# A change to a kernel

A Trainium2 kernel in Tile. Each change is traced through the code before it is run; then its result is given, and at the end why.

## The inputs

From the reference program:

~~~python
D_MODEL = 1024
BATCH = 1
SEQ = 256
DEPTH = 2
EPS = 1e-6
A_HEADS = 8
A_DHEAD = 64
A_QK = A_HEADS * 2 * A_DHEAD
A_V = A_HEADS * 2 * A_DHEAD
Q_BLOCK = 128
M_HEADS = 8
M_DQK = 64
M_DV = 128
M_QK = M_HEADS * M_DQK
M_V = M_HEADS * M_DV
CONV_K = 4
CHUNK = 64
F_BIAS_OFFSET = 3.0
D_FF = 2816
FFN_SCALE = 0.5
SPLIT_SIZES = [A_QK, A_QK, A_V, M_QK, M_QK, M_V, M_V, M_HEADS, M_HEADS, 2 * D_MODEL]
SPLIT_IDX = [int(v) for v in np.cumsum(SPLIT_SIZES)[:-1]]
C_IN = int(sum(SPLIT_SIZES))
kernel_name = "hybrid_diffattn_mlstm_macaron"
_drawn_inputs = setup_inputs
def setup_inputs(seed: int = 0) -> dict:
    key = jax.random.key(seed)
    ks = iter(jax.random.split(key, 32))
    L = DEPTH
    def nrm(shape, scale):
        return scale * jax.random.normal(next(ks), shape, jnp.float32)
    def gain(shape):
        return 1.0 + nrm(shape, 0.05)
    return {
        "x": nrm((BATCH, SEQ, D_MODEL), 1.0),
        "ffn1_norm_pre": gain((L, D_MODEL)),
        "ffn1_w_gu": nrm((L, D_MODEL, 2 * D_FF), D_MODEL ** -0.5),
        "ffn1_w_down": nrm((L, D_FF, D_MODEL), D_FF ** -0.5),
        "ffn1_norm_post": gain((L, D_MODEL)),
        "mix_norm_pre": gain((L, D_MODEL)),
        "w_in": nrm((L, D_MODEL, C_IN), D_MODEL ** -0.5),
        "attn_lam_q1": nrm((L, A_DHEAD), 0.1),
        "attn_lam_k1": nrm((L, A_DHEAD), 0.1),
        "attn_lam_q2": nrm((L, A_DHEAD), 0.1),
        "attn_lam_k2": nrm((L, A_DHEAD), 0.1),
        "attn_norm_w": gain((L, 2 * A_DHEAD)),
        "conv_w": nrm((L, CONV_K, 2 * M_QK), CONV_K ** -0.5),
        "conv_b": nrm((L, 2 * M_QK), 0.02),
        "igate_b": nrm((L, M_HEADS), 0.1),
        "fgate_b": F_BIAS_OFFSET + nrm((L, M_HEADS), 0.5),
        "mlstm_norm_w": gain((L, M_HEADS, M_DV)),
        "w_proj_a": nrm((L, A_V, D_MODEL), A_V ** -0.5),
        "w_proj_m": nrm((L, M_V, D_MODEL), M_V ** -0.5),
        "gate_b": nrm((L, 2 * D_MODEL), 0.01),
        "w_out": nrm((L, D_MODEL, D_MODEL), D_MODEL ** -0.5),
        "mix_norm_post": gain((L, D_MODEL)),
        "ffn2_norm_pre": gain((L, D_MODEL)),
        "ffn2_w_gu": nrm((L, D_MODEL, 2 * D_FF), D_MODEL ** -0.5),
        "ffn2_w_down": nrm((L, D_FF, D_MODEL), D_FF ** -0.5),
        "ffn2_norm_post": gain((L, D_MODEL)),
    }
def setup_inputs(seed=0):
    import zlib
    import numpy as np
    out = dict(_drawn_inputs(seed))
    spreads = {}
    factors = {'attn_lam_q2': 3.45, 'conv_b': 3.218, 'igate_b': 64.0, 'gate_b': 8.0}
    for name, (base, spread) in spreads.items():
        noise = np.random.default_rng([zlib.crc32(name.encode()), seed]).standard_normal(out[name].shape)
        drawn = base * np.exp(spread * noise) if base else spread * noise
        out[name] = __import__('jax').numpy.asarray(drawn.astype(out[name].dtype))
    for name, factor in factors.items():
        out[name] = (out[name] * factor).astype(out[name].dtype)
    return out
~~~

## The kernel

This version passes the check below. Parts that the changes do not touch are left out, as marked.

~~~python
import heapq
import math
from contextlib import ExitStack
import concourse.bass as bass
import concourse.tile as tile
from concourse import mybir
from concourse.masks import make_identity
from concourse._compat import with_exitstack
F32 = mybir.dt.float32
F32R = mybir.dt.float32r
BF16 = mybir.dt.bfloat16
AF = mybir.ActivationFunctionType
ALU = mybir.AluOpType
AX = mybir.AxisListType
P = 128
D = 1024
KD = D // P
T = 2
FF = 2816
FC = 256
NCH = FF // FC
H = 8
EPS = 1e-6
NEG = -1e30
AHEAD = 4
RAW_BUFS = 5
W_BUFS = 8
MM_NS = 216
TR_NS = 107
ATT_STEP0 = 7000
ATT_STEP1 = 5000
REC_STEP = 3500
COLS = 49
class WeightStream:
    def __init__(self, nc, raw, hi, lo):
        self.nc, self.raw, self.hi, self.lo = nc, raw, hi, lo
        self.specs, self.index, self.done, self.next = [], {}, {}, 0
    def add(self, key, src, dims):
        self.index[key] = len(self.specs)
        self.specs.append((src, dims))
    def _emit(self, i):
# ... lines 42 to 47 left out
        raw = self.raw.tile([P, D], F32, tag="raw", name=f"raw{i}")
# ... lines 49 to 51 left out
        hi = self.hi.tile([P, D], F32R, tag="whi", name=f"whi{i}")
        lo = self.lo.tile([P, D], F32R, tag="wlo", name=f"wlo{i}")
# ... lines 54 to 56 left out
    def load_to(self, n):
        while self.next < min(n, len(self.specs)):
            self._emit(self.next)
            self.next += 1
    def get(self, key):
        i = self.index[key]
        self.load_to(i + AHEAD + 1)
        return self.done[i]
class Flow:
    def __init__(self):
        self.now, self.heap, self.count = 0, [], 0
    def spawn(self, gen, wait):
        task = [False]
        self._push(wait, gen, task)
        return task
    def _push(self, wait, gen, task):
        heapq.heappush(self.heap, (self.now + wait, self.count, gen, task))
        self.count += 1
    def step(self):
        ready, _, gen, task = heapq.heappop(self.heap)
        self.now = max(self.now, ready)
        try:
            cost, wait = next(gen)
        except StopIteration:
            task[0] = True
            return
        self.now += cost
        self._push(wait, gen, task)
    def ran(self, n):
        self.now += MM_NS * n
        while self.heap and self.heap[0][0] <= self.now:
            self.step()
    def need(self, *tasks):
        while not all(t[0] for t in tasks):
            self.step()
@with_exitstack
def kernel_body(ctx: ExitStack, tc: tile.TileContext, I, out):
    nc = tc.nc
    x_in = I["x"]
    L = I["w_in"].shape[0]
    ctx.enter_context(tc.manual_schedule(engines={mybir.EngineType.PE}))
    flow = Flow()
    const = ctx.enter_context(tc.tile_pool(name="const", bufs=1))
    big = ctx.enter_context(tc.tile_pool(name="big", bufs=13))
    xtp = ctx.enter_context(tc.tile_pool(name="xtp", bufs=1))
    raw_pool = ctx.enter_context(tc.tile_pool(name="raw", bufs=RAW_BUFS))
    hi_pool = ctx.enter_context(tc.tile_pool(name="whi", bufs=W_BUFS))
    lo_pool = ctx.enter_context(tc.tile_pool(name="wlo", bufs=W_BUFS))
    w4 = ctx.enter_context(tc.tile_pool(name="w4", bufs=5))
    wb = ctx.enter_context(tc.tile_pool(name="wb", bufs=2))
    w2 = ctx.enter_context(tc.tile_pool(name="w2", bufs=4))
    w1 = ctx.enter_context(tc.tile_pool(name="w1", bufs=6))
    sm = ctx.enter_context(tc.tile_pool(name="sm", bufs=3))
    acc = ctx.enter_context(tc.tile_pool(name="acc", bufs=2, space=bass.MemoryType.PSUM))
    mm = ctx.enter_context(tc.tile_pool(name="mm", bufs=2, space=bass.MemoryType.PSUM))
    tr = ctx.enter_context(tc.tile_pool(name="tr", bufs=2, space=bass.MemoryType.PSUM))
    def bt(nm, dt=F32, n=D):
        return big.tile([P, n], dt, tag="big", name=nm)
    W = WeightStream(nc, raw_pool, hi_pool, lo_pool)
    def add_ffn(l, n):
        gu, dn = I[f"ffn{n}_w_gu"][l], I[f"ffn{n}_w_down"][l]
        guv = gu.rearrange("(k p) (g f) -> p k g f", p=P, g=2)
        for c in range(NCH):
            for kp in range(KD // 2):
                src = [(guv[:, 2 * kp + j, :, c * FC:(c + 1) * FC], (j,)) for j in range(2)]
                W.add((l, n, "gu", c, kp), src, (2, 2, FC))
            for k in range(2 * c - 2, 2 * c if c < NCH - 1 else 2 * NCH):
                if k >= 0:
                    W.add((l, n, "dn", k), [(dn[k * P:(k + 1) * P, :], ())], (D,))
    C0 = dict(q=0, k=1024, v=2048, mq=3072, mk=3584, mv=4096, mo=5120, gate=6144, gl=6160)
    CHUNKS = [("q", 0), ("k", 0), ("va", 0), ("vg", 0), ("q", 1), ("k", 1), ("v", 1), ("mq", 0), ("mk", 0),
              ("mv", 0), ("mv", 1), ("mo", 0), ("mo", 1)]
    GLC = [("gl", 0), ("gl", 1), ("gl", 2), ("gl", 3)]
    SHAPES = {"va": (4, 256), "vg": (3, 272)}
    def add_chunk(l, c):
        w = I["w_in"][l].rearrange("(k p) c -> p k c", p=P)
        nk, n = SHAPES.get(c[0], (2, 512))
        for k in range(0, KD, nk):
            kk = min(nk, KD - k)
            ks = slice(k, k + kk)
            if c[0] == "vg":
                src = [(w[:, ks, 2304:2560], (slice(None), slice(0, 256))),
                       (w[:, ks, 6144:6160], (slice(None), slice(256, 272)))]
            else:
# ... lines 141 to 143 left out
    def add_proj(l, n):
        for k in range(KD):
            W.add((l, n, k), [(I[n][l, k * P:(k + 1) * P, :], ())], (D,))
# ... lines 147 to 156 left out
    x = const.tile([P, T, D], F32, name="x")
    first_row = const.tile([KD, P], F32, name="first_row")
    for hh in range(2):
# ... lines 160 to 166 left out
    ident = const.tile([P, P], F32, name="ident")
    make_identity(nc, ident)
    nhalf = const.tile([P, 16], F32, name="nhalf")
    nc.gpsimd.memset(nhalf, -0.5)
    qmask = const.tile([P, P], F32, name="qmask")
# ... lines 172 to 174 left out
    smask = const.tile([P, P], F32, name="smask")
# ... lines 176 to 178 left out
    econst = const.tile([P, 16], F32, name="econst")
    nc.gpsimd.memset(econst, math.e)
    ones_h = const.tile([H, 256], F32, name="ones_h")
    nc.gpsimd.memset(ones_h, 1.0)
    cols = const.tile([P, L * COLS], F32, name="cols")
    lamn = const.tile([P, L], F32, name="lamn")
    gbias = const.tile([P, L, 2 * H], F32, name="gbias")
    def small_operands():
        rows = sm.tile([L * COLS, P], F32, tag="rows", name="rows", bufs=1)
        lamv = w2.tile([P, L, 4, 64], F32, tag="w2", name="lamv")
# ... lines 189 to 199 left out
        pc = tr.tile([P, 512], F32, tag="tr", name="pcols")
        nc.tensor.transpose(out=pc[:, :L * COLS], in_=rows, identity=ident[:L * COLS, :L * COLS])
        nc.vector.tensor_copy(cols, pc[:, :L * COLS])
        for l in range(L):
# ... lines 204 to 206 left out
            dots = sm.tile([P, 2], F32, tag="dots", name=f"dots{l}", bufs=2)
            prod = w1.tile([P, 2, 64], F32, tag="w1", name=f"prod{l}")
# ... lines 209 to 211 left out
            ex = sm.tile([P, 2], F32, tag="dots", name=f"lamexp{l}", bufs=2)
# ... lines 213 to 216 left out
    def row(ap, nm):
        b = wb.tile([P, D], F32, tag="wb", name=nm)
        nc.sync.dma_start(out=b, in_=ap.partition_broadcast(P))
        return b
    def split_out(dst_h, dst_l, src):
        nc.scalar.copy(dst_h, src)
        nc.vector.tensor_tensor(dst_l, src, dst_h.bitcast(F32), op=ALU.subtract)
    def scaled_split_out(dst_h, dst_l, src, w):
        nc.scalar.activation(dst_h, src, AF.Copy, scale=w)
        nc.vector.scalar_tensor_tensor(dst_l, src, w, dst_h.bitcast(F32), op0=ALU.mult, op1=ALU.subtract)
    def new_xT(t, nm):
        return tuple(xtp.tile([P, KD, P], F32R, tag=f"xT{p}{t}", name=f"{nm}{p}{t}") for p in "hl")
    def transposes(src, g, nm):
        pt = tr.tile([P, 4, P], F32, tag="tr", name=f"{nm}p{g}")
        for j in range(4):
            k = 4 * g + j
            nc.tensor.transpose(out=pt[:, j, :], in_=src[:, k * P:(k + 1) * P], identity=ident)
        return pt
    def transposed(src, xT, nm):
        for g in range(2):
            pt = transposes(src, g, nm)
            split_out(xT[0][:, 4 * g:4 * g + 4, :], xT[1][:, 4 * g:4 * g + 4, :], pt)
            yield 4 * TR_NS, 300
    def squares(src, scale, nm, halves):
        ss = sm.tile([P, 2], F32, tag="ss", name=f"{nm}_ss")
        for hh in halves:
            junk = w2.tile([P, 512], BF16, tag="junk", name=f"{nm}_j{hh}", bufs=2)
            nc.scalar.activation(junk, src[:, 512 * hh:512 * hh + 512], AF.Square, scale=scale,
                                 accum_out=ss[:, hh:hh + 1])
        return ss
    def rsqrt(dst, ss, eps, nm):
        v = sm.tile([P, 1], F32, tag="rv", name=f"{nm}_v")
        nc.gpsimd.tensor_scalar(v, ss[:, 0:1], ss[:, 1:2], eps, op0=ALU.add, op1=ALU.add)
        nc.gpsimd.tensor_tensor(dst, v, nhalf[:, 0:1], op=ALU.pow)
    def inverse_rms(t, rt, nm):
        ss = squares(x[:, t, :], 1.0 / 32.0, nm, range(2))
        rsqrt(rt[:, t:t + 1], ss, EPS, nm)
    class Sublayer:
        def __init__(self, i, post, pre):
            self.post_row, self.pre_row = post, pre
            self.nm = f"s{i + 1}"
        def begin(self):
            self.post = self.pre = None
            if self.pre_row is not None:
                self.rt = sm.tile([P, T], F32, tag="rt", name=f"{self.nm}rt", bufs=2)
                self.xT, self.tasks = [None] * T, [None] * T
        def load(self):
            self.post = row(self.post_row, f"{self.nm}post")
            if self.pre_row is not None:
                self.pre = row(self.pre_row, f"{self.nm}pre")
        def prepare(self, t):
            if self.pre is not None:
                self.xp = w4.tile([P, D], F32, tag="w4", name=f"{self.nm}xp{t}")
                for hh in range(2):
                    s = slice(512 * hh, 512 * hh + 512)
                    nc.vector.tensor_tensor(self.xp[:, s], x[:, t, s], self.pre[:, s], op=ALU.mult)
            self.yw = w4.tile([P, D], F32, tag="w4", name=f"{self.nm}yw{t}")
            self.xw = w4.tile([P, D], F32, tag="w4", name=f"{self.nm}xw{t}") if self.pre is not None else None
            self.ss = sm.tile([P, 2], F32, tag="ss", name=f"{self.nm}ss{t}")
        def half(self, t, y, hh, scale):
            s = slice(512 * hh, 512 * hh + 512)
            junk = w2.tile([P, 512], BF16, tag="junk", name=f"{self.nm}_j{t}{hh}", bufs=2)
            nc.scalar.activation(junk, y[:, s], AF.Square, scale=scale, accum_out=self.ss[:, hh:hh + 1])
            nc.vector.tensor_tensor(self.yw[:, s], y[:, s], self.post[:, s], op=ALU.mult)
            if self.pre is not None:
                nc.vector.tensor_tensor(self.xw[:, s], self.yw[:, s], self.pre[:, s], op=ALU.mult)
        def finish(self, t):
            r = sm.tile([P, 1], F32, tag="rr", name=f"{self.nm}r{t}")
            rsqrt(r, self.ss, 4.0 * EPS, f"{self.nm}y{t}")
            hs = [slice(512 * hh, 512 * hh + 512) for hh in range(2)]
            if self.pre is not None:
                for s in hs:
                    nc.vector.scalar_tensor_tensor(self.xw[:, s], self.xw[:, s], r, self.xp[:, s],
                                                   op0=ALU.mult, op1=ALU.add)
                self.xT[t] = new_xT(t, f"{self.nm}xT")
                self.tasks[t] = flow.spawn(transposed(self.xw, self.xT[t], f"{self.nm}xT{t}"), 2200)
            for s in hs:
                nc.vector.scalar_tensor_tensor(x[:, t, s], self.yw[:, s], r, x[:, t, s], op0=ALU.mult, op1=ALU.add)
                if self.pre is None:
                    nc.sync.dma_start(out=out[0, t * P:(t + 1) * P, s], in_=x[:, t, s])
            if self.pre is not None:
                inverse_rms(t, self.rt, f"{self.nm}n{t}")
    def mm3(ps, s, w, first, last):
        sh, sl = s
        wh, wl = w
        nc.tensor.matmul(ps, lhsT=sh, rhs=wh, start=first, stop=False)
        nc.tensor.matmul(ps, lhsT=sh, rhs=wl, start=False, stop=False)
        nc.tensor.matmul(ps, lhsT=sl, rhs=wh, start=False, stop=last)
        flow.ran(3)
    def dense(y, s, w, first, last, halves=(0, 1)):
        for hh in halves:
            c = slice(512 * hh, 512 * hh + 512)
            mm3(y[:, c], s, (w[0][:, c], w[1][:, c]), first, last)
    def dense_tail(ys, n, ks, operand, weights, prepare, half, finish):
        for t in range(T):
            prepare(t)
            for hh in range(2):
                for k in ks:
                    dense(ys[t], operand(t, k), weights(k), k == 0, k == n - 1, (hh,))
                half(t, ys[t], hh)
            finish(t)
    def ffn(l, n, sub_in, so):
        ys = [acc.tile([P, D], F32, tag="acc", name=f"y{l}{n}_{t}") for t in range(T)]
        hT = {}
        tasks = {}
        def hidden(c, t, hh):
            pt = tr.tile([P, 2, P], F32, tag="tr", name=f"hp{l}{n}_{c}_{t}")
            for j in range(2):
                nc.tensor.transpose(out=pt[:, j, :], in_=hh[:, j * P:(j + 1) * P], identity=ident)
            split_out(hT[c][0][:, t], hT[c][1][:, t], pt)
            yield 2 * TR_NS, 0
        def gu(c):
            for t in range(T):
                if c == 0:
                    flow.need(sub_in.tasks[t])
                xh, xl = sub_in.xT[t]
                rt = sub_in.rt[:, t:t + 1]
                ps = mm.tile([P, 512], F32, tag="mm", name=f"gu{l}{n}_{c}_{t}")
                for k in range(KD):
                    w = [p[:, k % 2].rearrange("p g f -> p (g f)") for p in W.get((l, n, "gu", c, k // 2))]
                    mm3(ps, (xh[:, k, :], xl[:, k, :]), w, k == 0, k == KD - 1)
                if t == 0:
                    hT[c] = [big.tile([P, T, 2, P], F32R, tag="big", name=f"hT{p}{l}{n}_{c}") for p in "hl"]
                sg = w1.tile([P, FC], F32, tag="w1", name=f"sg{l}{n}_{c}_{t}")
                nc.scalar.activation(sg, ps[:, 0:FC], AF.Silu, scale=rt)
                hh = w1.tile([P, FC], F32, tag="w1", name=f"hh{l}{n}_{c}_{t}")
                nc.vector.scalar_tensor_tensor(hh, ps[:, FC:], rt, sg, op0=ALU.mult, op1=ALU.mult)
                tasks[c, t] = flow.spawn(hidden(c, t, hh), 1700)
        def operand(t, k):
            c, j = divmod(k, 2)
            flow.need(tasks[c, t])
            return hT[c][0][:, t, j, :], hT[c][1][:, t, j, :]
        def weights(k):
            return W.get((l, n, "dn", k))
        for c in range(NCH):
            gu(c)
            if 1 <= c < NCH - 1:
                for k in (2 * c - 2, 2 * c - 1):
                    for t in range(T):
                        dense(ys[t], operand(t, k), weights(k), k == 0, False)
            if c == 0:
                so.load()
        dense_tail(ys, 2 * NCH, range(2 * NCH - 4, 2 * NCH), operand, weights, so.prepare,
                   lambda t, y, hh: so.half(t, y, hh, 1.0 / 16.0), so.finish)
    def mix(l, sub_in, so):
        cb = l * COLS
        rt = sub_in.rt
        rq = sm.tile([P, T], F32, tag="rq", name=f"rq{l}", bufs=2)
        rh = sm.tile([P, T], F32, tag="rh", name=f"rh{l}", bufs=2)
        def chunk(c, handle):
            nk, n = SHAPES.get(c[0], (2, 512))
            for t in range(T):
                if c == CHUNKS[0]:
                    flow.need(sub_in.tasks[t])
                    nc.vector.tensor_scalar_mul(rq[:, t:t + 1], rt[:, t:t + 1], 0.125)
                    nc.vector.tensor_scalar_mul(rh[:, t:t + 1], rt[:, t:t + 1], 0.5)
                xh, xl = sub_in.xT[t]
                ps = mm.tile([P, 512], F32, tag="mm", name=f"in{l}_{c[0]}{c[1]}_{t}")
                for k in range(KD):
                    w = [p[:, k % nk] for p in W.get((l, "in", c, k // nk))]
                    mm3(ps[:, :n], (xh[:, k, :], xl[:, k, :]), w, k == 0, k == KD - 1)
                handle(t, ps)
        def proj(n, sT, tasks):
            ys = [acc.tile([P, D], F32, tag="acc", name=f"{n}{l}_{t}") for t in range(T)]
            def operand(t, k):
                flow.need(*tasks[t])
                return sT(t, k)
            def weights(k):
                return W.get((l, n, k))
            for t in range(T):
                for k in range(KD // 2):
                    dense(ys[t], operand(t, k), weights(k), k == 0, False)
            return ys, KD, range(KD // 2, KD), operand, weights
        qT, kT, v, qk, mv, hm, mo, sel = ({} for _ in range(8))
        yaT, ymT = {}, {}
        joins = {}
        tasks = {}
        def to_T(dst, scale, g, nm):
            dst[g] = bt(f"{nm}T{l}_{g}").rearrange("p (h q) -> p h q", h=4)
            def turn(t, s):
                pt = tr.tile([P, 4, P], F32, tag="tr", name=f"{nm}p{l}_{g}_{t}")
                for j in range(4):
                    nc.tensor.transpose(out=pt[:, j, :], in_=s[:, j * P:(j + 1) * P], identity=ident)
                nc.vector.tensor_copy(dst[g][:, :, t * P:(t + 1) * P], pt)
                yield 4 * TR_NS, 600
            def handle(t, ps):
                s = w2.tile([P, 512], F32, tag="w2", name=f"{nm}{l}_{g}_{t}")
                nc.scalar.activation(s, ps, AF.Copy, scale=scale[:, t:t + 1])
                tasks[nm, g, t] = flow.spawn(turn(t, s), 1200)
            return handle
        gsb = sm.tile([P, T, 2 * H], F32, tag="gsb", name=f"gsb{l}", bufs=1)
        nMh = sm.tile([H, 384], F32R, tag="nMh", name=f"nMh{l}", bufs=1)
        nMl = sm.tile([H, 384], F32R, tag="nMl", name=f"nMl{l}", bufs=1)
        gtok = sm.tile([P, T, H], F32, tag="gtok", name=f"gtok{l}", bufs=1)
        em = sm.tile([P, T, H], F32, tag="em", name=f"em{l}", bufs=1)
        def gates():
            def s16(nm):
                return sm.tile([P, T, H], F32, tag="s16", name=f"{nm}{l}", bufs=8)
# ... lines 415 to 430 left out
            gp = tr.tile([P, 512], F32, tag="tr", name=f"gp{l}")
# ... lines 432 to 434 left out
            gT = w2.tile([H, 512], F32, tag="w2", name=f"gT{l}")
            F, g, M, m = (w1.tile([H, 256], F32, tag="w1", name=f"{n}{l}") for n in ("Fc", "gg", "Mx", "mt"))
# ... lines 437 to 445 left out
            sel[0] = sm.tile([H, H], F32R, tag="sel", name=f"sel{l}", bufs=1)
            nc.vector.tensor_copy(sel[0], ident[0:H, 0:H])
            yield 4 * TR_NS, 6000
            gp2 = tr.tile([P, 512], F32, tag="tr", name=f"gp2{l}")
# ... lines 450 to 457 left out
            yield 4 * TR_NS, 1000
        def v0(half):
            def handle(t, ps):
                dst = v[0][:, t, 2 * half:2 * half + 2, :].rearrange("p h d -> p (h d)")
                nc.scalar.activation(dst, ps[:, 0:256], AF.Copy, scale=rt[:, t:t + 1])
                if half:
                    nc.vector.scalar_tensor_tensor(gsb[:, t, :], ps[:, 256:272], rt[:, t:t + 1], gbias[:, l, :],
                                                   op0=ALU.mult, op1=ALU.add)
            return handle
        def v1(t, ps):
            nc.scalar.activation(v[1][:, t].rearrange("p h d -> p (h d)"), ps, AF.Copy, scale=rt[:, t:t + 1])
        def group_norm(src, g, mul, eps, nm):
            sq = w4.tile([P, T, 4, P], F32, tag="w4", name=f"{nm}sq{l}_{g}")
            nc.scalar.activation(sq, src, AF.Square)
            ss = sm.tile([P, 8], F32, tag="ss8", name=f"{nm}ss{l}_{g}")
            nc.vector.reduce_sum(ss, sq.rearrange("p t h v -> p (t h) v"), axis=AX.X)
            nc.vector.tensor_scalar(ss, ss, mul, eps, op0=ALU.mult, op1=ALU.add)
            r = sm.tile([P, 8], F32, tag="rr8", name=f"{nm}r{l}_{g}")
            nc.gpsimd.tensor_tensor(r, ss, nhalf[:, :8], op=ALU.pow)
            nc.vector.tensor_tensor(src, src, r.rearrange("p (t h) -> p t h", t=T).unsqueeze(3).broadcast_to([P, T, 4, P]),
                                    op=ALU.mult)
        def join(key, n, then, wait):
            joins[key] = joins.get(key, 0) + 1
            if joins[key] == n:
                tasks[key] = flow.spawn(then, wait)
        def attend(h, o):
            g, hh = divmod(h, 4)
            nm = f"{l}_{h}"
            q, k, va = qT[g], kT[g], v[g]
            S = acc.tile([P, 2, 512], F32, tag="acc", name=f"S{nm}")
            for mp in range(2):
                r = slice(64 * mp, 64 * mp + 64)
                nc.tensor.matmul(S[:, mp, 0:2 * P], lhsT=q[r, hh, P:2 * P], rhs=k[r, hh, :], start=True, stop=True)
            for mp in range(2):
                r = slice(64 * mp, 64 * mp + 64)
                nc.tensor.matmul(S[:, mp, 2 * P:3 * P], lhsT=q[r, hh, 0:P], rhs=k[r, hh, 0:P], start=True, stop=True)
            d1 = S[:, :, 0:2 * P]
            d0 = S[:, :, 2 * P:3 * P]
            dg = S[:, :, P:3 * P].rearrange("p m (b k) -> p m b k", b=2)
            nc.vector.tensor_tensor(dg, dg, qmask.unsqueeze(1).unsqueeze(1).broadcast_to([P, 2, 2, P]), op=ALU.add)
            nmx = sm.tile([P, T, 2], F32, tag="nmx", name=f"nmx{nm}")
            nc.vector.tensor_reduce(nmx[:, 1, :], d1, axis=AX.X, op=ALU.max, negate=True)
            nc.vector.tensor_reduce(nmx[:, 0, :], d0, axis=AX.X, op=ALU.max, negate=True)
            p1 = w2.tile([P, 2, 2 * P], F32, tag="w2", name=f"p1{nm}")
            p0 = w1.tile([P, 2, P], F32, tag="w1", name=f"p0{nm}")
            sums = sm.tile([P, T, 2], F32, tag="sums", name=f"sums{nm}")
            for mp in range(2):
                nc.scalar.activation(p1[:, mp, :], d1[:, mp, :], AF.Exp, bias=nmx[:, 1, mp:mp + 1],
                                     accum_out=sums[:, 1, mp:mp + 1])
                nc.scalar.activation(p0[:, mp, :], d0[:, mp, :], AF.Exp, bias=nmx[:, 0, mp:mp + 1],
                                     accum_out=sums[:, 0, mp:mp + 1])
            rec = sm.tile([P, T, 2], F32, tag="rec", name=f"rec{nm}")
            nc.vector.reciprocal(rec, sums)
            ratio = sm.tile([P, T], F32, tag="ratio", name=f"ratio{nm}")
            nc.vector.scalar_tensor_tensor(ratio, sums[:, :, 0], lamn[:, l:l + 1], rec[:, :, 1],
                                           op0=ALU.mult, op1=ALU.mult)
            a = w1.tile([P, 3, P], F32, tag="w1", name=f"a{nm}")
            nc.vector.scalar_tensor_tensor(a[:, 0, :], p0[:, 1, :], ratio[:, 0:1], p0[:, 0, :],
                                           op0=ALU.mult, op1=ALU.add)
            nc.vector.scalar_tensor_tensor(a[:, 1:3, :].rearrange("p b k -> p (b k)"), p1[:, 1, :],
                                           ratio[:, 1:2], p1[:, 0, :], op0=ALU.mult, op1=ALU.add)
            yield 1280, 7500
            pt = tr.tile([P, 3, P], F32, tag="tr", name=f"apt{nm}")
            for j in range(3):
                nc.tensor.transpose(out=pt[:, j, :], in_=a[:, j, :], identity=ident)
            aT = w1.tile([P, 3, P], F32, tag="w1", name=f"aT{nm}")
            nc.scalar.copy(aT, pt)
            yield 3 * TR_NS, 1800
            po = tr.tile([P, T, P], F32, tag="tr", name=f"po{nm}")
            nc.tensor.matmul(po[:, 0, :], lhsT=aT[:, 0, :], rhs=va[:, 0, hh, :], start=True, stop=True)
            nc.tensor.matmul(po[:, 1, :], lhsT=aT[:, 1, :], rhs=va[:, 0, hh, :], start=True, stop=False)
            nc.tensor.matmul(po[:, 1, :], lhsT=aT[:, 2, :], rhs=va[:, 1, hh, :], start=False, stop=True)
            nc.vector.tensor_tensor(o[:, :, hh, :], po, rec[:, :, 0:1].broadcast_to([P, T, P]), op=ALU.mult)
            join(("ya", g), 4, attended(g, o), 0)
            yield 640, 0
        def attended(g, o):
            group_norm(o, g, 1.0 / P, EPS, "on")
            yield 0, 6000
            yaT[g] = tuple(bt(f"ya{p}{l}_{g}", F32R).rearrange("p (t h q) -> p t h q", t=T, h=4) for p in "hl")
            for t in range(T):
                pt = tr.tile([P, 4, P], F32, tag="tr", name=f"ypt{l}_{g}_{t}")
                for j in range(4):
                    nc.tensor.transpose(out=pt[:, j, :], in_=o[:, t, j, :], identity=ident)
                yh, yl = (z[:, t].rearrange("p h q -> p (h q)") for z in yaT[g])
                scaled_split_out(yh, yl, pt.rearrange("p h q -> p (h q)"), cols[:, cb + 40:cb + 41])
                yield 4 * TR_NS, 0
        def conv(c, base):
            s = w4.tile([P, T, 512], F32, tag="w4", name=f"{c[0]}{l}")
            def turn():
                for jp in range(2):
                    pt = tr.tile([P, 2, T * P], F32, tag="tr", name=f"{c[0]}p{l}_{jp}")
# ... lines 549 to 555 left out
                    for j in range(2):
                        i = base + 2 * jp + j
                        w = [cols[:, cb + 8 * n + i:cb + 8 * n + i + 1] for n in range(4)]
                        bias = cols[:, cb + 32 + i:cb + 33 + i]
                        y = w1.tile([P, T * P], F32, tag="w1", name=f"cv{l}_{i}")
                        nc.scalar.activation(y, pt[:, j, :], AF.Identity, scale=w[3], bias=bias)
                        for n in (2, 1, 0):
                            o = 3 - n
                            nc.vector.scalar_tensor_tensor(y[:, o:], pt[:, j, :T * P - o], w[n], y[:, o:],
                                                           op0=ALU.mult, op1=ALU.add)
                        th = w1.tile([P, T * P], F32, tag="w1", name=f"ct{l}_{i}")
                        nc.scalar.activation(th, y, AF.Tanh, scale=0.5)
                        nc.vector.scalar_tensor_tensor(qk[jp][:, base // 2 + j, :], th, 1.0, y, op0=ALU.add, op1=ALU.mult)
                    yield 4 * TR_NS, 3500
            def handle(t, ps):
                nc.scalar.activation(s[:, t, :], ps, AF.Copy, scale=rt[:, t:t + 1])
                if t == 1:
                    tasks[c[0]] = flow.spawn(turn(), 1500)
            chunk(c, handle)
        def to_mv(g):
            mv[g] = bt(f"mv{l}_{g}", n=T * 4 * (P + 1)).rearrange("p (t h v) -> p t h v", t=T, h=4)
            nc.gpsimd.memset(mv[g][:, :, :, P:], 1.0)
            def handle(t, ps):
                nc.scalar.activation(mv[g][:, t, :, 0:P], ps.rearrange("p (h d) -> p h d", h=4), AF.Copy,
                                     scale=rt[:, t:t + 1])
            return handle
        def recur(h):
            g, hh = divmod(h, 4)
            nm = f"{l}_{h}"
            z = acc.tile([P, 2, 512], F32, tag="acc", name=f"z{nm}")
            A, S = z[:, 0, :], z[:, 1, :]
            nc.tensor.matmul(A[:, 0:384], lhsT=sel[0][:, h:h + 1].broadcast_to([H, P]), rhs=nMh, start=True, stop=False)
            nc.tensor.matmul(A[:, 0:384], lhsT=sel[0][:, h:h + 1].broadcast_to([H, P]), rhs=nMl, start=False, stop=True)
            r = slice(64 * (h % 2), 64 * (h % 2) + 64)
            qc, kc = qk[g][r, hh // 2, :], qk[g][r, 2 + hh // 2, :]
            nc.tensor.matmul(S[:, 0:256], lhsT=kc[:, 0:P], rhs=qc, start=True, stop=True)
            nc.tensor.matmul(S[:, 256:384], lhsT=kc[:, P:], rhs=qc[:, P:], start=True, stop=True)
            dg = A.rearrange("p (a b) -> p a b", a=2)[:, :, 0:P]
            nc.vector.tensor_tensor(dg, dg, smask.unsqueeze(1).broadcast_to([P, 2, P]), op=ALU.add)
            p = w1.tile([P, 384], F32, tag="w1", name=f"mp{nm}")
            nc.scalar.activation(p[:, 0:256], A[:, 0:256], AF.Exp, bias=gtok[:, 0, h:h + 1])
            nc.scalar.activation(p[:, 256:384], A[:, 256:384], AF.Exp, bias=gtok[:, 1, h:h + 1])
            ps = w1.tile([P, 384], F32, tag="w1", name=f"mps{nm}")
            nc.vector.tensor_tensor(ps, S[:, 0:384], p, op=ALU.mult)
            yield 960, 4500
            m = mv[g]
            num = tr.tile([P, T, 256], F32, tag="tr", name=f"num{nm}")
            e = P + 1
            nc.tensor.matmul(num[:, 0, 0:e], lhsT=ps[:, 0:P], rhs=m[:, 0, hh, :], start=True, stop=True)
            nc.tensor.matmul(num[:, 1, 0:e], lhsT=ps[:, P:2 * P], rhs=m[:, 0, hh, :], start=True, stop=False)
            nc.tensor.matmul(num[:, 1, 0:e], lhsT=ps[:, 2 * P:], rhs=m[:, 1, hh, :], start=False, stop=True)
            dn = sm.tile([P, T], F32, tag="dn", name=f"dn{nm}")
            nc.vector.tensor_tensor(dn, num[:, :, P], em[:, :, h], op=ALU.max)
            nc.vector.scalar_tensor_tensor(dn, num[:, :, P], -1.0, dn, op0=ALU.mult, op1=ALU.max)
            rc = sm.tile([P, T], F32, tag="rc", name=f"rc{nm}")
            nc.vector.reciprocal(rc, dn)
            if g not in hm:
                hm[g] = bt(f"hm{l}_{g}").rearrange("p (t h v) -> p t h v", t=T, h=4)
            nc.vector.tensor_tensor(hm[g][:, :, hh, :], num[:, :, 0:P], rc.unsqueeze(2).broadcast_to([P, T, P]),
                                    op=ALU.mult)
            join(("hm", g), 4, normed(g), 0)
            yield 640, 0
        def normed(g):
            group_norm(hm[g], g, 4.0 / P, 4.0 * EPS, "hn")
            join(("ym", g), 2, gated(g), 5000)
            yield 0, 0
        def gated(g):
# ... lines 623 to 627 left out
            for t in range(T):
                pt = tr.tile([P, 4, P], F32, tag="tr", name=f"mpt{l}_{g}_{t}")
# ... lines 630 to 635 left out
        def to_mo(g):
            mo[g] = bt(f"mo{l}_{g}").rearrange("p (t h v) -> p t h v", t=T, h=4)
            def handle(t, ps):
                nc.scalar.activation(mo[g][:, t].rearrange("p h d -> p (h d)"), ps, AF.Tanh, scale=rh[:, t:t + 1])
                if t == 1:
                    join(("ym", g), 2, gated(g), 1000)
            return handle
        def spread(first, heads, start, step):
            for i, h in enumerate(heads):
                flow.spawn(first(h), start + step * i)
        def need_joined(key):
            while key not in tasks:
                flow.step()
            flow.need(tasks[key])
# ... lines 650 to 656 left out
        o0 = w4.tile([P, T, 4, P], F32, tag="w4", name=f"o{l}_0")
# ... lines 658 to 663 left out
        o1 = w4.tile([P, T, 4, P], F32, tag="w4", name=f"o{l}_1")
# ... lines 665 to 668 left out
        need_joined(("ya", 1))
        flow.need(tasks["gates"], tasks["mq"], tasks["mk"])
        spread(recur, range(0, 4), 500, REC_STEP)
        chunk(("mv", 1), to_mv(1))
# ... lines 673 to 676 left out
        def gate_row(i):
            b = w2.tile([P, 512], F32, tag="gb", name=f"gb{l}_{i}", bufs=2)
            nc.sync.dma_start(out=b, in_=I["gate_b"][l, 512 * i:512 * i + 512].partition_broadcast(P))
            return b
        gb = [gate_row(0), gate_row(1)]
        ma, gm = {}, {}
        def to_ma(t, y, hh):
            s = slice(512 * hh, 512 * hh + 512)
            nc.scalar.copy(ma[t][:, s], y[:, s])
        def ma_tile(t):
            ma[t] = bt(f"ma{l}_{t}")
        dense_tail(*proj("w_proj_a", lambda t, k: tuple(z[:, t, k % 4, :] for z in yaT[k // 4]), [(), ()]),
                   ma_tile, to_ma, lambda t: None)
        def to_gate(i):
            s = slice(512 * (i % 2), 512 * (i % 2) + 512)
            def handle(t, ps):
                z = w2.tile([P, 512], F32, tag="w2", name=f"gz{l}_{i}_{t}")
                nc.vector.scalar_tensor_tensor(z, ps, rt[:, t:t + 1], gb[i], op0=ALU.mult, op1=ALU.add)
                if i < 2:
                    nc.scalar.activation(z, z, AF.Tanh, scale=0.5)
                    nc.vector.scalar_tensor_tensor(ma[t][:, s], z, 1.0, ma[t][:, s], op0=ALU.add, op1=ALU.mult)
                else:
                    if i == 2:
                        gm[t] = bt(f"gm{l}_{t}")
                    nc.scalar.activation(gm[t][:, s], z, AF.Tanh, scale=0.5)
            return handle
        for i in range(4):
            chunk(("gl", i), to_gate(i))
# ... lines 705 to 707 left out
        need_joined(("ym", 1))
        mT, merged, u = [None] * T, [[None], [None]], {}
        def u_tile(t):
            u[t] = w4.tile([P, D], F32, tag="w4", name=f"mu{l}_{t}")
        def merge(t, y, hh):
            s = slice(512 * hh, 512 * hh + 512)
            nc.vector.scalar_tensor_tensor(u[t][:, s], gm[t][:, s], 1.0, y[:, s], op0=ALU.add, op1=ALU.mult)
            nc.vector.tensor_tensor(u[t][:, s], u[t][:, s], ma[t][:, s], op=ALU.add)
        def merge_done(t):
            mT[t] = new_xT(t, f"mT{l}")
            merged[t][0] = flow.spawn(transposed(u[t], mT[t], f"mT{l}_{t}"), 1700)
        dense_tail(*proj("w_proj_m", lambda t, k: tuple(z[:, t, k % 4, :] for z in ymT[k // 4]), [(), ()]),
                   u_tile, merge, merge_done)
        dense_tail(*proj("w_out", lambda t, k: tuple(z[:, k, :] for z in mT[t]), merged),
                   so.prepare, lambda t, y, hh: so.half(t, y, hh, 1.0 / 32.0), so.finish)
    norms = (("ffn1_norm_pre", "ffn1_norm_post"), ("mix_norm_pre", "mix_norm_post"),
             ("ffn2_norm_pre", "ffn2_norm_post"))
    order = [(l, n) for l in range(L) for n in range(3)]
    subs = []
    for i, (l, n) in enumerate(order):
        after = order[i + 1] if i + 1 < len(order) else None
        subs.append(Sublayer(i, I[norms[n][1]][l], I[norms[after[1]][0]][after[0]] if after else None))
    sub = Sublayer(-1, None, I["ffn1_norm_pre"][0])
    sub.begin()
    first_cols = const.tile([P, KD], F32, name="first_cols")
    def first(t):
        if t == 0:
            pc = tr.tile([P, 512], F32, tag="tr", name="pfirst")
            nc.tensor.transpose(out=pc[:, :KD], in_=first_row, identity=ident[:KD, :KD])
            nc.vector.tensor_copy(first_cols, pc[:, :KD])
        for g in range(2):
            pt = transposes(x[:, t, :], g, f"x0T{t}")
            for j in range(4):
                k = 4 * g + j
                scaled_split_out(sub.xT[t][0][:, k, :], sub.xT[t][1][:, k, :], pt[:, j, :], first_cols[:, k:k + 1])
            yield 4 * TR_NS, 500
    for t in range(T):
        sub.xT[t] = new_xT(t, "x0T")
        sub.tasks[t] = flow.spawn(first(t), 0 if t == 0 else 4000)
# ... lines 747 to 757 left out
_INS = ["x", "ffn1_norm_pre", "ffn1_w_gu", "ffn1_w_down", "ffn1_norm_post", "mix_norm_pre", "w_in",
# ... lines 759 to 761 left out
_OUTS = [((1, 256, 1024), "float32")]
def kernel(**inputs):
# ... lines 764 to 770 left out
    for name in _INS:
        a = _np.ascontiguousarray(inputs[name])
        arrays[f"in_{name}_dram"] = a
        args[name] = nc.dram_tensor(f"in_{name}_dram", a.shape, _mybir.dt.from_np(a.dtype), kind="ExternalInput").ap()
    shape, dtype = _OUTS[0]
    out = nc.dram_tensor("out_0_dram", shape, _mybir.dt.from_np(_np.dtype(dtype)), kind="ExternalOutput").ap()
# ... lines 777 to 781 left out
~~~

## The check

Each version is built for the chip and then run in the instruction-level simulator with its race detector on. The run must end, and the outputs must be finite and agree with the reference within bounds. A version can fail by a data race, a semaphore race, a deadlock, NaN or inf, wrong values, a read of memory that it has not written, or a refusal by the build. The simulator fills memory that was never written with NaN and refuses most reads of bytes that still belong to an earlier tile. Tile gives a tile its slot at its first write; tiles of one tag take their slots in the order in which the code first writes them, while other ready work may be reordered; a deadlock over slots is found when the kernel is built. The race detector takes semaphore waits and drains, with what follows from them, as order. Queue order serves between TensorE's matmuls and transposes, except in the row-tile case below; on another engine it does not order a compute instruction's write after an earlier compute instruction's read, whatever the distance. It also counts as data races, when nothing orders them, two engines on one PSUM bank and 32-partition quadrant, reads included; two matmuls from different row tiles of one tiling mode into one bank and quadrant; and two Pool instructions in which different Q7 cores both read or both write the same 16 partitions, the cores being counted from each operand's start partition. A wait on an engine's compute instruction covers its earlier compute instructions. Most reads of SBUF or PSUM bytes last written under another tensor's name are refused, padding included.

## Change 1, to the kernel above

~~~diff
--- before.py
+++ after.py
@@ -107,7 +107,7 @@
     w2 = ctx.enter_context(tc.tile_pool(name="w2", bufs=4))
     w1 = ctx.enter_context(tc.tile_pool(name="w1", bufs=6))
     sm = ctx.enter_context(tc.tile_pool(name="sm", bufs=3))
-    acc = ctx.enter_context(tc.tile_pool(name="acc", bufs=2, space=bass.MemoryType.PSUM))
+    acc = ctx.enter_context(tc.tile_pool(name="acc", bufs=4, space=bass.MemoryType.PSUM))
     mm = ctx.enter_context(tc.tile_pool(name="mm", bufs=2, space=bass.MemoryType.PSUM))
     tr = ctx.enter_context(tc.tile_pool(name="tr", bufs=2, space=bass.MemoryType.PSUM))
     def bt(nm, dt=F32, n=D):
@@ -276,26 +276,33 @@
         def half(self, t, y, hh, scale):
             s = slice(512 * hh, 512 * hh + 512)
             junk = w2.tile([P, 512], BF16, tag="junk", name=f"{self.nm}_j{t}{hh}", bufs=2)
-            nc.scalar.activation(junk, y[:, s], AF.Square, scale=scale, accum_out=self.ss[:, hh:hh + 1])
-            nc.vector.tensor_tensor(self.yw[:, s], y[:, s], self.post[:, s], op=ALU.mult)
+            nc.scalar.activation(junk, y, AF.Square, scale=scale, accum_out=self.ss[:, hh:hh + 1])
+            nc.vector.tensor_tensor(self.yw[:, s], y, self.post[:, s], op=ALU.mult)
             if self.pre is not None:
                 nc.vector.tensor_tensor(self.xw[:, s], self.yw[:, s], self.pre[:, s], op=ALU.mult)
         def finish(self, t):
             r = sm.tile([P, 1], F32, tag="rr", name=f"{self.nm}r{t}")
             rsqrt(r, self.ss, 4.0 * EPS, f"{self.nm}y{t}")
             hs = [slice(512 * hh, 512 * hh + 512) for hh in range(2)]
-            if self.pre is not None:
+            yw = self.yw
+            def update(s):
+                nc.vector.scalar_tensor_tensor(x[:, t, s], yw[:, s], r, x[:, t, s], op0=ALU.mult, op1=ALU.add)
+            if self.pre is None:
                 for s in hs:
-                    nc.vector.scalar_tensor_tensor(self.xw[:, s], self.xw[:, s], r, self.xp[:, s],
-                                                   op0=ALU.mult, op1=ALU.add)
-                self.xT[t] = new_xT(t, f"{self.nm}xT")
-                self.tasks[t] = flow.spawn(transposed(self.xw, self.xT[t], f"{self.nm}xT{t}"), 2200)
+                    update(s)
+                    nc.sync.dma_start(out=out[0, t * P:(t + 1) * P, s], in_=x[:, t, s])
+                return
             for s in hs:
-                nc.vector.scalar_tensor_tensor(x[:, t, s], self.yw[:, s], r, x[:, t, s], op0=ALU.mult, op1=ALU.add)
-                if self.pre is None:
-                    nc.sync.dma_start(out=out[0, t * P:(t + 1) * P, s], in_=x[:, t, s])
-            if self.pre is not None:
+                nc.vector.scalar_tensor_tensor(self.xw[:, s], self.xw[:, s], r, self.xp[:, s],
+                                               op0=ALU.mult, op1=ALU.add)
+            xw, xT = self.xw, new_xT(t, f"{self.nm}xT")
+            def task():
+                yield from transposed(xw, xT, f"{self.nm}xT{t}")
+                for s in hs:
+                    update(s)
                 inverse_rms(t, self.rt, f"{self.nm}n{t}")
+            self.xT[t] = xT
+            self.tasks[t] = flow.spawn(task(), 2200)
     def mm3(ps, s, w, first, last):
         sh, sl = s
         wh, wl = w
@@ -303,20 +310,22 @@
         nc.tensor.matmul(ps, lhsT=sh, rhs=wl, start=False, stop=False)
         nc.tensor.matmul(ps, lhsT=sl, rhs=wh, start=False, stop=last)
         flow.ran(3)
+    def new_y(nm):
+        return [acc.tile([P, 512], F32, tag="acc", name=f"{nm}_{hh}") for hh in range(2)]
     def dense(y, s, w, first, last, halves=(0, 1)):
         for hh in halves:
             c = slice(512 * hh, 512 * hh + 512)
-            mm3(y[:, c], s, (w[0][:, c], w[1][:, c]), first, last)
+            mm3(y[hh], s, (w[0][:, c], w[1][:, c]), first, last)
     def dense_tail(ys, n, ks, operand, weights, prepare, half, finish):
         for t in range(T):
             prepare(t)
             for hh in range(2):
                 for k in ks:
                     dense(ys[t], operand(t, k), weights(k), k == 0, k == n - 1, (hh,))
-                half(t, ys[t], hh)
+                half(t, ys[t][hh], hh)
             finish(t)
     def ffn(l, n, sub_in, so):
-        ys = [acc.tile([P, D], F32, tag="acc", name=f"y{l}{n}_{t}") for t in range(T)]
+        ys = [new_y(f"y{l}{n}_{t}") for t in range(T)]
         hT = {}
         tasks = {}
         def hidden(c, t, hh):
@@ -377,7 +386,7 @@
                     mm3(ps[:, :n], (xh[:, k, :], xl[:, k, :]), w, k == 0, k == KD - 1)
                 handle(t, ps)
         def proj(n, sT, tasks):
-            ys = [acc.tile([P, D], F32, tag="acc", name=f"{n}{l}_{t}") for t in range(T)]
+            ys = [new_y(f"{n}{l}_{t}") for t in range(T)]
             def operand(t, k):
                 flow.need(*tasks[t])
                 return sT(t, k)
@@ -484,27 +493,25 @@
             g, hh = divmod(h, 4)
             nm = f"{l}_{h}"
             q, k, va = qT[g], kT[g], v[g]
-            S = acc.tile([P, 2, 512], F32, tag="acc", name=f"S{nm}")
+            S = [acc.tile([P, 512], F32, tag="acc", name=f"S{nm}_{mp}") for mp in range(2)]
             for mp in range(2):
                 r = slice(64 * mp, 64 * mp + 64)
-                nc.tensor.matmul(S[:, mp, 0:2 * P], lhsT=q[r, hh, P:2 * P], rhs=k[r, hh, :], start=True, stop=True)
-            for mp in range(2):
-                r = slice(64 * mp, 64 * mp + 64)
-                nc.tensor.matmul(S[:, mp, 2 * P:3 * P], lhsT=q[r, hh, 0:P], rhs=k[r, hh, 0:P], start=True, stop=True)
-            d1 = S[:, :, 0:2 * P]
-            d0 = S[:, :, 2 * P:3 * P]
-            dg = S[:, :, P:3 * P].rearrange("p m (b k) -> p m b k", b=2)
-            nc.vector.tensor_tensor(dg, dg, qmask.unsqueeze(1).unsqueeze(1).broadcast_to([P, 2, 2, P]), op=ALU.add)
+                nc.tensor.matmul(S[mp][:, 0:2 * P], lhsT=q[r, hh, P:2 * P], rhs=k[r, hh, :], start=True, stop=True)
+                nc.tensor.matmul(S[mp][:, 2 * P:3 * P], lhsT=q[r, hh, 0:P], rhs=k[r, hh, 0:P], start=True, stop=True)
             nmx = sm.tile([P, T, 2], F32, tag="nmx", name=f"nmx{nm}")
-            nc.vector.tensor_reduce(nmx[:, 1, :], d1, axis=AX.X, op=ALU.max, negate=True)
-            nc.vector.tensor_reduce(nmx[:, 0, :], d0, axis=AX.X, op=ALU.max, negate=True)
             p1 = w2.tile([P, 2, 2 * P], F32, tag="w2", name=f"p1{nm}")
             p0 = w1.tile([P, 2, P], F32, tag="w1", name=f"p0{nm}")
             sums = sm.tile([P, T, 2], F32, tag="sums", name=f"sums{nm}")
             for mp in range(2):
-                nc.scalar.activation(p1[:, mp, :], d1[:, mp, :], AF.Exp, bias=nmx[:, 1, mp:mp + 1],
+                d1 = S[mp][:, 0:2 * P]
+                d0 = S[mp][:, 2 * P:3 * P]
+                dg = S[mp][:, P:3 * P].rearrange("p (b k) -> p b k", b=2)
+                nc.vector.tensor_tensor(dg, dg, qmask.unsqueeze(1).broadcast_to([P, 2, P]), op=ALU.add)
+                nc.vector.tensor_reduce(nmx[:, 1, mp:mp + 1], d1, axis=AX.X, op=ALU.max, negate=True)
+                nc.vector.tensor_reduce(nmx[:, 0, mp:mp + 1], d0, axis=AX.X, op=ALU.max, negate=True)
+                nc.scalar.activation(p1[:, mp, :], d1, AF.Exp, bias=nmx[:, 1, mp:mp + 1],
                                      accum_out=sums[:, 1, mp:mp + 1])
-                nc.scalar.activation(p0[:, mp, :], d0[:, mp, :], AF.Exp, bias=nmx[:, 0, mp:mp + 1],
+                nc.scalar.activation(p0[:, mp, :], d0, AF.Exp, bias=nmx[:, 0, mp:mp + 1],
                                      accum_out=sums[:, 0, mp:mp + 1])
             rec = sm.tile([P, T, 2], F32, tag="rec", name=f"rec{nm}")
             nc.vector.reciprocal(rec, sums)
@@ -582,8 +589,7 @@
         def recur(h):
             g, hh = divmod(h, 4)
             nm = f"{l}_{h}"
-            z = acc.tile([P, 2, 512], F32, tag="acc", name=f"z{nm}")
-            A, S = z[:, 0, :], z[:, 1, :]
+            A, S = (acc.tile([P, 512], F32, tag="acc", name=f"{n}{nm}") for n in ("zA", "zS"))
             nc.tensor.matmul(A[:, 0:384], lhsT=sel[0][:, h:h + 1].broadcast_to([H, P]), rhs=nMh, start=True, stop=False)
             nc.tensor.matmul(A[:, 0:384], lhsT=sel[0][:, h:h + 1].broadcast_to([H, P]), rhs=nMl, start=False, stop=True)
             r = slice(64 * (h % 2), 64 * (h % 2) + 64)
@@ -682,7 +688,7 @@
         ma, gm = {}, {}
         def to_ma(t, y, hh):
             s = slice(512 * hh, 512 * hh + 512)
-            nc.scalar.copy(ma[t][:, s], y[:, s])
+            nc.scalar.copy(ma[t][:, s], y)
         def ma_tile(t):
             ma[t] = bt(f"ma{l}_{t}")
         dense_tail(*proj("w_proj_a", lambda t, k: tuple(z[:, t, k % 4, :] for z in yaT[k // 4]), [(), ()]),
@@ -711,7 +717,7 @@
             u[t] = w4.tile([P, D], F32, tag="w4", name=f"mu{l}_{t}")
         def merge(t, y, hh):
             s = slice(512 * hh, 512 * hh + 512)
-            nc.vector.scalar_tensor_tensor(u[t][:, s], gm[t][:, s], 1.0, y[:, s], op0=ALU.add, op1=ALU.mult)
+            nc.vector.scalar_tensor_tensor(u[t][:, s], gm[t][:, s], 1.0, y, op0=ALU.add, op1=ALU.mult)
             nc.vector.tensor_tensor(u[t][:, s], u[t][:, s], ma[t][:, s], op=ALU.add)
         def merge_done(t):
             mT[t] = new_xT(t, f"mT{l}")
~~~

### Trace

1. The hunks, in order.
 - `acc`: bufs 2 → 4, PSUM pool.
 - `half`: `y` becomes a whole [P, 512] tile where it was `y[:, s]`.
 - `finish`: `yw`, `xw`, `xT` are captured in locals. The `x` update and `inverse_rms` move into a spawned `task()` after `transposed`. The last sublayer returns early.
 - `new_y`, `dense`, `dense_tail`, `ffn`, `proj`: an accumulator is a list of two [P, 512] tiles, tag "acc".
 - `attend`: `S` becomes two tiles. Matmul order becomes mp0, mp0, mp1, mp1, and mask, max and Exp run per mp.
 - `recur`: `A` and `S` are two tiles.
 - `to_ma`, `merge`: `y` replaces `y[:, s]`.

2. PSUM space. An old acc tile was 1024 fp32 = 4 KiB = 2 banks, and 2 of them made 4 banks. A new tile is 512 fp32 = 2048 bytes = 1 bank, and 4 of them make 4 banks. `mm` takes 2. `tr` takes 2: its largest shapes, [P, 512] and [P, 2, 256], are one bank each. The total is 8 of 8, as before.

3. Consumers of the new list. `mm3(y[hh], ...)` writes columns 0..511 of one tile from `w[0][:, c]`, which is 512 wide. `half(t, ys[t][hh], hh)` hands one tile on. Its readers are `activation(junk, y, ...)` with junk [P, 512], `tensor_tensor(self.yw[:, s], y, self.post[:, s])`, `copy(ma[t][:, s], y)` and the multiply in `merge`. All are 512 wide, and each VectorE instruction has one PSUM input. The Trainium skill's PSUM page limits VectorE to one PSUM tensor input, so these are legal. No printed `y[:, ...]` remains on a list. Lines 650-656, 673-676, 705-707 and 747-757 are left out.

4. Accumulation. For ffn, `k == 0` sets start in c = 1 on each of y0_0, y0_1, y1_0 and y1_1. A middle chunk, c = 5, adds k = 8, 9. The tail runs k = 18..21, and stop falls at k = 21 = 2*11 - 1. Each tile owns its bank, so the `first_mm` of one half cannot clear the bits of another.

5. Can four single slots deadlock where two double slots did not? PE follows code order. The yields and waits on `Flow` must first be compared. `task()` yields exactly what `transposed` yields, the `attend` and `recur` yields are untouched, and each `mm3` still counts 3. The emitted order of tasks between matmuls is therefore unchanged.
 Slots by hand in `proj`: the first dense of t = 0 takes y0_0 and then y0_1. A `recur` stepped in between by `flow.ran` takes zA and zS, leaving one slot for y0_1. A second `recur` waits for zA and zS, which the Exp, the mask add and the `ps` multiply release without any later PE instruction.
 A `recur` emitted after y1_0 and before the tail would have found both old slots held (y0, y1), which a passing build excludes. At y1_0's first write the old kernel already needed a whole free pair. Each new tile is also released no later than its old pair. No cycle follows.

6. Row tiles. In `attend`, `r` is rows 0-63 for mp 0 and 64-127 for mp 1, and each writes only `S[mp]`, its own bank. Could a later head's S_0 land in a bank last written from rows 64-127? Yes, since slots are now single banks. The new matmul waits for the release, however, and so for the Exp and VectorE readers. `dg` covers columns 128..383, so it waits on both old matmuls, and that order does not lean on the PE queue. In `recur`, `A` comes from rows 0-7 and `S` from 64*(h%2), again one bank each, with a release between uses.

7. Layout in `attend`. `S[mp][:, P:3 * P]` is 256 columns, which `"p (b k) -> p b k"` with b = 2 turns into [P, 2, 128]. The mask is `qmask.unsqueeze(1).broadcast_to([P, 2, P])`. Columns 128..255 are query block 1 on key block 1, and 256..383 are query block 0 on key block 0, the same diagonal blocks as before. Columns 0..383 are all written by the two matmuls; 384..511 are never read.

8. Order within one mp. `dg` is added in place, then `tensor_reduce(nmx[:, 1, mp:mp + 1], d1)` and its d0 partner each give [P, 1], then Exp reads that column as bias. For mp = 1 VectorE writes other columns of `nmx` while ScalarE may read mp = 0's, so bytes are disjoint. VectorE on S[1] beside ScalarE on S[0] is two banks, which the PSUM page says does not collide. `sums` has its four columns filled before `reciprocal(rec, sums)`.

9. `recur`: `A.rearrange("p (a b) -> p a b", a=2)[:, :, 0:P]` on [P, 512] gives columns 0..127 and 256..383, inside the 384 written. Exp reads 0..383. The product reads `S[:, 0:384]`, written by two matmuls of 256 and 128 columns. This closes.

10. Closures in `finish`. Does task 0 pick up tile 1's `self.yw` or `self.xw` after `prepare(1)` rebinds them? `task` uses the locals `yw`, `xw`, `xT`, `r`, `t` and `hs` of its own call. `self.rt` is set once in `begin`. The capture is sound.

11. Who reads `x` or `rt` before the deferred update is emitted? Tile derives dependencies from code order, so a consumer emitted earlier would see old or unwritten bytes. In `gu`, `flow.need(sub_in.tasks[t])` at c == 0 precedes the Silu and the multiply that read `rt`. A task is marked done only at StopIteration, after `update` and `inverse_rms`. In `chunk`, the same need precedes the `tensor_scalar_mul` into `rq` and `rh`.
 `rt` column 0 may be read before column 1 is written, but reads are per column. In `prepare(1)` of the same sublayer, `x[:, 1]` is read while task 0 touches only `x[:, 0]`. The next sublayer's `prepare` comes after its `need`s for both t. The order in which mix calls its chunks lies in left-out lines, but `rq` and `xT` already depended on that first chunk.

12. w4, 5 slots. First writes run xp0, yw0, xw0, xp1, yw1, xw1. The sixth, xw1 in `half(1, ...)`, needs a release. yw0 now lives until task 0's `update`, longer than before, and xw0 until its transposes. xp0 is last read by the `xw` multiply-add still directly in `finish(0)`, and that needs only `r` and earlier halves, so xw1 gets xp0's slot. Even without it, task 0 reads nothing of tile 1.
 After w_proj_m, u0 and u1 are transposed before `prepare(0)`, because w_out's first k = 0..3 call `flow.need` for both t. The next w4 writers in mix (o0, `group_norm`'s `sq`, `conv`) come after both needs. ffn has none before its own `prepare`.

13. sm tags. "rr", 3 slots: r0 and r1 are both live until their tasks, two of three. "ss": ss0 is released by `rsqrt`, and ss1 and the two squares tiles follow in code order, each with VectorE, Pool or ScalarE readers only. "xT*" has one slot: w_out's last read of mT[t] precedes `finish(t)`, and `gu(10)` precedes the ffn tail, so the first write of the new xT finds old readers already emitted.

14. Last sublayer: `update(s)` then the output DMA of `x[:, t, s]`, both halves, then `return`. Previously the same pairs were issued, and the DMA depends on the update.

15. Weighing. No printed line gives a fault. The riskiest new access is the deferred write of `x[:, t]` and `rt[:, t]`, closed by `flow.need(sub_in.tasks[t])` before the first `rt` read and by the captured `yw = self.yw`. Next is the single-bank rotation of acc, closed by the unchanged flow order and by release before reuse. The values are the same arithmetic in another order of issue. The forecast is that the version passes.

Verdict before the run: it passes the check (chance of passing: 90 in 100).

### Result

The version passed the check.

## Why change 1 passed

A near version read memory that it had not written, or went out of bounds:

~~~text
RuntimeError: Attempt to read data for sbuf tensor s1yw1_1755 (id: 329) accessed memory that's uninitialized
~~~

From that version to this one:

~~~diff
--- before.py
+++ after.py
@@ -285,6 +285,7 @@
             rsqrt(r, self.ss, 4.0 * EPS, f"{self.nm}y{t}")
             hs = [slice(512 * hh, 512 * hh + 512) for hh in range(2)]
+            yw = self.yw
             def update(s):
-                nc.vector.scalar_tensor_tensor(x[:, t, s], self.yw[:, s], r, x[:, t, s], op0=ALU.mult, op1=ALU.add)
+                nc.vector.scalar_tensor_tensor(x[:, t, s], yw[:, s], r, x[:, t, s], op0=ALU.mult, op1=ALU.add)
             if self.pre is None:
                 for s in hs:
~~~

The easiest place to break is the deferred residual update. `task()` runs `update(s)` only after both yields of `transposed`, by which time `dense_tail` has called `prepare(1)` and rebound `self.yw` to `yw1`. A closure looks up attributes of `self` when it runs, so `yw = self.yw`, taken inside `finish(t)`, is what keeps tile 0's buffer in the update. That rule is ordinary Python, visible in the code.

The near version had `self.yw[:, s]` in `update`, and its run reports uninitialized bytes of `s1yw1_1755`: the first sublayer's `yw` for t = 1. Likely the reader is tile 0's update of the second half. By the printed costs, ignoring other heap entries, task 0 becomes ready 2200 after the spawn and finishes emitting only during the second half of t = 1. `half(1, ...)` has then written columns 0..511 of `yw1` and not 512..1023. The message does not name the reading instruction.

The kernel before the change read `self.yw` too, but inside `finish(t)` itself, before any rebinding. `xw` and `xT` are likewise captured. `rt` needs no capture, since `begin` sets it once, and `flow.need(sub_in.tasks[t])` holds its first reader until the task is exhausted.

On a chip. No chip run of this version is shown, and a pass in the simulator leaves that open.

The trace in hindsight. The forecast was right. Step 10 decided it: it asked whether task 0 picks up tile 1's `self.yw` after `prepare(1)` and closed on the captured local, exactly the line the near version lacks. Step 11 closed the matching consumer side, that `rt` and `x` are used only after the task ends. The pass settles for the checker the slot doubts of steps 5, 12 and 13, where the longer life of `yw0` and `r0` and the single-bank `acc` rotation were argued from emission order. Step 11 relied on left-out lines for the order of mix's calls; step 3 noted left-out lines that it could not inspect.

To carry over. When work is moved from straight-line code into a deferred generator or closure, check each `self` attribute it reads for a rebinding between the spawn and the run, and check that the value is captured at the spawn.
